# Order of the vector engine's gate scaling in the tail of each layer

A Trainium2 kernel in raw Bass, reviewed for correctness before it was run.

## The reference

~~~python
import math
import jax, jax.numpy as jnp
from jax import lax
import numpy as np
D_MODEL = 1024
BATCH = 1
SEQ = 512
DEPTH = 2
N_MIXERS = 2
N_HEADS = 16
HEAD_DIM = D_MODEL // N_HEADS
ATTN_WIDTH = N_HEADS * HEAD_DIM
Q_BLOCK = 128
CONV_WIDTH = D_MODEL
CONV_TAPS = 3
PLE_DIM = 256
N_ATTN_LAYERS = (DEPTH + 1) // 2
N_CONV_LAYERS = DEPTH // 2
ATTN_IN_COLS = 4 * ATTN_WIDTH + N_HEADS
CONV_IN_COLS = 4 * CONV_WIDTH
RMS_EPS = 1e-6
kernel_name = "fox_shortconv_interleaved_hybrid"
def rmsnorm(x, g):
    xf = x.astype(jnp.float32)
    y = xf * lax.rsqrt(jnp.mean(xf * xf, axis=-1, keepdims=True) + RMS_EPS)
    return (y * g.astype(jnp.float32)).astype(x.dtype)
def fox_attention(q, k, v, log_f):
    b, s, h, dh = q.shape
    nb = s // Q_BLOCK
    scale = 1.0 / math.sqrt(dh)
    c = jnp.cumsum(log_f, axis=1)
    c_keys = jnp.transpose(c, (0, 2, 1))
    q_blocks = jnp.transpose(q.reshape(b, nb, Q_BLOCK, h, dh), (1, 0, 2, 3, 4))
    c_blocks = jnp.transpose(c.reshape(b, nb, Q_BLOCK, h), (1, 0, 3, 2))
    starts = jnp.arange(nb, dtype=jnp.int32) * Q_BLOCK
    k_pos = jnp.arange(s, dtype=jnp.int32)
    def one_block(args):
        qi, ci, start = args
        logits = jnp.einsum('bqhd,bkhd->bhqk', qi, k).astype(jnp.float32) * scale
        logits = logits + ci[..., :, None] - c_keys[:, :, None, :]
        q_pos = start + jnp.arange(Q_BLOCK, dtype=jnp.int32)
        causal = k_pos[None, :] <= q_pos[:, None]
        logits = jnp.where(causal[None, None], logits, -jnp.inf)
        probs = jax.nn.softmax(logits, axis=-1)
        return jnp.einsum('bhqk,bkhd->bqhd', probs.astype(v.dtype), v)
    out = lax.map(one_block, (q_blocks, c_blocks, starts))
    return jnp.transpose(out, (1, 0, 2, 3, 4)).reshape(b, s, h, dh)
def fox_mixer(h, w_in, b_f, w_out):
    b, s, _ = h.shape
    proj = h @ w_in
    q = proj[..., 0 * ATTN_WIDTH:1 * ATTN_WIDTH].reshape(b, s, N_HEADS, HEAD_DIM)
    k = proj[..., 1 * ATTN_WIDTH:2 * ATTN_WIDTH].reshape(b, s, N_HEADS, HEAD_DIM)
    v = proj[..., 2 * ATTN_WIDTH:3 * ATTN_WIDTH].reshape(b, s, N_HEADS, HEAD_DIM)
    z = proj[..., 3 * ATTN_WIDTH:4 * ATTN_WIDTH]
    f_logit = proj[..., 4 * ATTN_WIDTH:].astype(jnp.float32) + b_f.astype(jnp.float32)
    log_f = jax.nn.log_sigmoid(f_logit)
    o = fox_attention(q, k, v, log_f).reshape(b, s, ATTN_WIDTH)
    return (o * jax.nn.silu(z)) @ w_out
def causal_depthwise_conv(u, w):
    s = u.shape[1]
    u_pad = jnp.pad(u, ((0, 0), (CONV_TAPS - 1, 0), (0, 0)))
    y = u_pad[:, 0:s] * w[0]
    for tap in range(1, CONV_TAPS):
        y = y + u_pad[:, tap:tap + s] * w[tap]
    return y
def conv_mixer(h, w_in, conv_w, w_out):
    proj = h @ w_in
    gate_b = proj[..., 0 * CONV_WIDTH:1 * CONV_WIDTH]
    gate_c = proj[..., 1 * CONV_WIDTH:2 * CONV_WIDTH]
    h_in = proj[..., 2 * CONV_WIDTH:3 * CONV_WIDTH]
    z = proj[..., 3 * CONV_WIDTH:4 * CONV_WIDTH]
    y = gate_b * causal_depthwise_conv(gate_c * h_in, conv_w)
    return (y * jax.nn.silu(z)) @ w_out
def setup_inputs(seed: int = 0) -> dict:
    key = jax.random.key(seed)
    ks = jax.random.split(key, 16)
    f32 = jnp.float32
    d = D_MODEL
    x = jax.random.normal(ks[0], (BATCH, SEQ, d), f32)
    p = jax.random.normal(ks[1], (DEPTH, BATCH, SEQ, PLE_DIM), f32)
    attn_w_in = jax.random.normal(ks[2], (N_ATTN_LAYERS, d, ATTN_IN_COLS), f32) * d ** -0.5
    attn_b_f = jax.random.uniform(ks[3], (N_ATTN_LAYERS, N_HEADS), f32, 1.0, 4.0)
    attn_w_out = jax.random.normal(ks[4], (N_ATTN_LAYERS, ATTN_WIDTH, d), f32) * ATTN_WIDTH ** -0.5
    conv_w_in = jax.random.normal(ks[5], (N_CONV_LAYERS, d, CONV_IN_COLS), f32) * d ** -0.5
    conv_kernel = jax.random.normal(ks[6], (N_CONV_LAYERS, CONV_TAPS, CONV_WIDTH), f32) * CONV_TAPS ** -0.5
    conv_w_out = jax.random.normal(ks[7], (N_CONV_LAYERS, CONV_WIDTH, d), f32) * CONV_WIDTH ** -0.5
    norm_pre = 1.0 + 0.05 * jax.random.normal(ks[8], (DEPTH, d), f32)
    norm_post = 1.0 + 0.05 * jax.random.normal(ks[9], (DEPTH, d), f32)
    pe_norm = 1.0 + 0.05 * jax.random.normal(ks[10], (DEPTH, d), f32)
    pe_w_gate = jax.random.normal(ks[11], (DEPTH, d, d), f32) * d ** -0.5
    pe_w_proj = jax.random.normal(ks[12], (DEPTH, PLE_DIM, d), f32) * PLE_DIM ** -0.5
    return {"x": x, "p": p,
            "attn_w_in": attn_w_in, "attn_b_f": attn_b_f, "attn_w_out": attn_w_out,
            "conv_w_in": conv_w_in, "conv_kernel": conv_kernel, "conv_w_out": conv_w_out,
            "norm_pre": norm_pre, "norm_post": norm_post,
            "pe_norm": pe_norm, "pe_w_gate": pe_w_gate, "pe_w_proj": pe_w_proj}
def reference(x, p, attn_w_in, attn_b_f, attn_w_out, conv_w_in, conv_kernel, conv_w_out,
              norm_pre, norm_post, pe_norm, pe_w_gate, pe_w_proj):
    for i in range(DEPTH):
        h = rmsnorm(x, norm_pre[i])
        j = i // N_MIXERS
        if i % N_MIXERS == 0:
            y = fox_mixer(h, attn_w_in[j], attn_b_f[j], attn_w_out[j])
        else:
            y = conv_mixer(h, conv_w_in[j], conv_kernel[j], conv_w_out[j])
        x = x + rmsnorm(y, norm_post[i])
        gate = jax.nn.sigmoid(rmsnorm(x, pe_norm[i]) @ pe_w_gate[i])
        x = x + gate * (p[i] @ pe_w_proj[i])
    return x
_drawn_inputs = setup_inputs
def setup_inputs(seed=0):
    import zlib
    import numpy as np
    out = dict(_drawn_inputs(seed))
    spreads = {}
    factors = {'pe_norm': 5.23}
    for name, (base, spread) in spreads.items():
        noise = np.random.default_rng([zlib.crc32(name.encode()), seed]).standard_normal(out[name].shape)
        drawn = base * np.exp(spread * noise) if base else spread * noise
        out[name] = __import__('jax').numpy.asarray(drawn.astype(out[name].dtype))
    for name, factor in factors.items():
        out[name] = (out[name] * factor).astype(out[name].dtype)
    return out
~~~

## The kernel before

This version passed the check below.

Parts that the change does not touch are left out, as marked.

~~~python
from contextlib import ExitStack
import numpy as np
import concourse.bass as bass
from concourse import mybir
F32 = mybir.dt.float32
F32R = mybir.dt.float32r
ALU = mybir.AluOpType
ACT = mybir.ActivationFunctionType
P = 128
SEQ = 512
D = 1024
KT = D // P
TT = SEQ // P
HEADS = 16
DH = D // HEADS
PAIRS = HEADS // 2
PLE = 256
PLE_KT = PLE // P
TAPS = 3
EPS = 1e-6
MASKED = -1e30
RING = 4
RAW = 2
LOGIT_BUFS = 4
PT_STEP = (TT - 1) * P
PLE_STEPS = KT // 2
WIDE = 2
STEP_QKVZ = 0
TAIL_STEPS = 2 * (KT - 1) + PLE_STEPS
STEP_OUT = [STEP_QKVZ + 4 * PAIRS, STEP_QKVZ + 4 * PAIRS + TAIL_STEPS + 4 * KT]
STEP_PLE = [s + KT - 1 for s in STEP_OUT]
STEP_GATE = [s + PLE_STEPS for s in STEP_PLE]
STEP_CONV = STEP_OUT[0] + TAIL_STEPS
SLOT_QKVZ = 0
SLOT_OUT = [SLOT_QKVZ + 4 * PAIRS, SLOT_QKVZ + 4 * PAIRS + 6 * KT]
SLOT_GATE = [s + KT for s in SLOT_OUT]
SLOT_CONV = SLOT_GATE[0] + KT
SLOTS = SLOT_GATE[1] + KT
PLE_AFTER = [6, 8]
F_PART = 32
TR_BANKS = 3
SUM_IN_PSUM = 3
USE_V = 0
USE_T = -8
ACT_H = [0, 3 * KT]
ACT_U = [KT, 4 * KT]
ACT_G = [2 * KT, 5 * KT]
SCORE_AT = {0: 0, 1: 1, 2: 2, 3: 3, 6: 4, 7: 5, 8: 6, 9: 7}
TRANSPOSE_AT = {3: 0, 4: 1, 5: 2, 6: 3, 9: 4, 10: 5, 11: 6, 12: 7}
PV_AT = {8: 0, 13: 1}
SUM_AT = {9: 0, 14: 1}
WEIGHTS_AT = 2
V_AT = 14
GROUPS = 16
PLE_COPY_AT = {1: [0], 2: [1], 3: [3]}
PLE_COPY_BEHIND = {2: [2]}
P_AT = 4
NORM_AFTER = KT - 3
SUMS = {1: [0], 3: [2, 1], 5: [4]}
MEANS = {3: 3, 5: 4}
TURN_0_WEIGHTS = {5: [0], 8: [1], 14: [2, 3]}
WARM = 11
LO_TILES = 2
# ... lines 64 to 70 left out
def tile_step(first, m):
    return first + m - (m > WIDE)
def trunk(nc, xT_in, pT_in, weights, f_in, b_f_in, pre_in, post_in, pe_in, taps_in, outT):
    negc_dram = nc.dram_tensor("negc_scratch", [HEADS, SEQ], F32).ap()
    ctx = ExitStack()
    with ctx:
        def sb(name, shape, dt=F32, at=ctx):
            return at.enter_context(nc.sbuf_tensor(name, shape, dt))
        def sem(name):
            return ctx.enter_context(nc.semaphore(name))
# ... lines 81 to 153 left out
        ps_pj = [ctx.enter_context(nc.psum_tensor(f"ps_pj{i}", [P, SEQ], F32)) for i in range(2)]
        ps_sc = [ctx.enter_context(nc.psum_tensor(f"ps_sc{i}", [P, SEQ], F32)) for i in range(2)]
        ps_tr = [ctx.enter_context(nc.psum_tensor(f"ps_tr{i}", [P, SEQ], F32)) for i in range(TR_BANKS)]
        ps_o = ctx.enter_context(nc.psum_tensor("ps_o", [P, SEQ], F32))
# ... lines 158 to 230 left out
        def last_step(slot):
            for l in range(2):
                for first_slot, first in ((SLOT_OUT[l], STEP_OUT[l]), (SLOT_GATE[l], STEP_GATE[l])):
                    m = slot - first_slot
                    if 0 <= m < KT:
                        return tile_step(first, m - (m == WIDE))
            return slot + (TAIL_STEPS - 2 * KT) * (slot >= SLOT_CONV)
        def parts(l, m):
# ... lines 239 to 362 left out
        def _(act):
# ... lines 364 to 483 left out
            def square(n, src):
                if n == 2 * KT:
                    act.wait_ge(g_scaled, WIDE + 1)
                    nc.scalar.activation(ps_wide[:], src, ACT.Square).then_inc(acc_done, 1)
                elif n % KT == 0:
                    act.wait_ge(ms_done, n // KT + 1)
                    nc.scalar.activation(acc[:], src, ACT.Square).then_inc(acc_done, 1)
# ... lines 491 to 493 left out
            for l in range(2):
# ... lines 495 to 498 left out
                for m in range(KT):
                    s = tile_step(STEP_OUT[l], m)
                    if m == WIDE:
                        act.wait_ge(wide_done, 2 * l + 1)
                        bank = ps_wide
# ... lines 504 to 509 left out
                    last = nc.scalar.activation(yT[:, m, :], bank[:], ACT.Copy, scale=g_post[:, l, m:m + 1])
                    if m != WIDE:
                        last.then_inc(pj_free[s % 2], 1)
                    if m < KT - 1:
# ... lines 514 to 536 left out
                def gate_copy(m):
                    wait(act, g_scaled, (WIDE + 1) * l)
                    s = STEP_GATE[l] + m
                    act.wait_ge(pj_done, s + 1)
# ... lines 541 to 555 left out
                for m in range(KT):
# ... lines 557 to 559 left out
                    for i, tokens in enumerate(parts(l, m)):
                        if m <= WIDE:
                            act.wait_ge(g_scaled, (WIDE + 1) * l + m + 1)
                        else:
                            s = tile_step(STEP_GATE[l], m) + i
# ... lines 565 to 589 left out
        def _(dve):
# ... lines 591 to 598 left out
                    wait(dve, x_sum, added)
                    nc.vector.tensor_tensor(x_sq[k][:], x_sq[other][:], x_sq[k][:], ALU.add).then_inc(x_sum, 1)
                    added += 1
            dve.wait_ge(f_half_done, 1)
            nc.vector.tensor_tensor(f_x[0][:], ps_sc[0][0:HEADS, :], f_half[:], ALU.add).then_inc(f_sum, 1)
            dve.wait_ge(rs_ready, 1)
            dve.wait_ge(f_sum, 1)
            nc.vector.tensor_tensor(f_x[1][:], f_x[0][:], rs[0:HEADS, :], ALU.mult).then_inc(f_scaled, 1)
            dve.wait_ge(g_loaded[1], 16)
            dve.wait_ge(f_scaled, 1)
            nc.vector.tensor_scalar(f_min[:], f_x[1][:], b_f[:], 0.0, ALU.add, ALU.min).then_inc(f_floor, 1)
            dve.wait_ge(f_floor, 1)
            dve.wait_ge(f_act, 3)
            nc.vector.tensor_tensor_scan(f_negc[:], f_ln[:], f_min[:], 0.0, ALU.add, ALU.subtract).then_inc(f_chain, 1)
            def score_logits(u, m0, jj):
                h, i, b, n = u // TT, u % TT, u % LOGIT_BUFS, (u % TT + 1) * P
                dve.wait_ge(sc_done, count(u + 1 - 8, 8, m0, jj))
                if i == 0:
                    dve.wait_ge(bias_ready[h], count(0, 4, m0, jj))
                if u >= LOGIT_BUFS:
                    dve.wait_ge(tr_done, count(USE_T + u - 4 + 1, 9, m0, jj))
                else:
                    wait(dve, tr_done, count(USE_T - 9 + u + 4 + 1, 9, m0, jj))
                nc.vector.memset(gap[:, b:b + 1], 0.0)
                nc.vector.tensor_tensor_reduce(out=logit[b][:, 0:n], in0=ps_sc[u % 2][:, 0:n], in1=bias[h][:, i, 0:n],
                                               scale=-1.0, scalar=3e38, op0=ALU.add, op1=ALU.min,
                                               accum_out=nmax[:, b:b + 1]).then_inc(logit_ready, 1)
            def normalise(u, m0, jj):
                b, n = u % LOGIT_BUFS, (u % TT + 1) * P
                dve.wait_ge(exp_done, count(u + 1 - 8, 8, m0, jj))
                nc.vector.reciprocal(rrec[:, b:b + 1], rsum[:, b:b + 1]).then_inc(rec_done, 1)
                dve.wait_ge(rec_done, count(u + 1 - 8, 8, m0, jj))
                nc.vector.tensor_scalar(logit[b][:, 0:n], logit[b][:, 0:n], rrec[:, b:b + 1], None, ALU.mult
                                        ).then_inc(prob_ready, 1)
            def pt_rest(u, m0, jj):
                n, i = USE_T + 9 * m0 + u, u % TT
                dve.wait_ge(pt_hi_done, count(u + 1 - 8, 8, m0, jj))
                nc.vector.tensor_tensor(causal(pt_lo, i), ps_tr[n % TR_BANKS][:, 0:(i + 1) * P].rearrange("p (k c) -> p k c", c=P),
                                        causal(pt_hi, i), ALU.subtract).then_inc(tr_free[n % TR_BANKS], 1)
            def head_sum(h, m0, jj):
                dve.wait_ge(o_half_done, count(h - 1, 2, m0, jj))
                own = slice(h * DH, h * DH + DH)
                nc.vector.tensor_tensor(o_u[own, :], ps_o[own, :], o_half[own, :], ALU.add).then_inc(o_free, 1)
            def turn(m0, jj, project, attend):
                m = m0 + 2 * jj
                b = m0 % 2
                s = STEP_QKVZ + 4 * m0
                def scale(j):
                    bank = (s + j) % 2
                    dve.wait_ge(pj_done, count(STEP_QKVZ + j + 1, 4, m0, jj))
                    nc.vector.scalar_tensor_tensor(scaled[j % 2][:], ps_pj[bank][:], DH ** -0.5 if j == 0 else 1.0,
                                                   rs[:], ALU.mult, ALU.mult).then_inc(pj_free[bank], 1)
                for g in range(GROUPS):
                    if g == 0 and attend:
                        scale(-1)
                    if g == 4 and project:
                        scale(0)
                    if g == 8 and project:
                        scale(1)
                    if g == 12 and project:
                        dve.wait_ge(q_lo_done, m + 1)
                        scale(2)
                    if attend and g in SCORE_AT:
                        score_logits(SCORE_AT[g], m0, jj)
                    if attend and g - 1 in SCORE_AT:
                        normalise(SCORE_AT[g - 1], m0, jj)
                    if attend and g in TRANSPOSE_AT:
                        pt_rest(TRANSPOSE_AT[g], m0, jj)
                    if g == 2 and attend:
                        dve.wait_ge(z_tanh_done, m)
                        nc.vector.scalar_tensor_tensor(z_silu[:], z_tanh[:], 1.0, scaled[1][:], ALU.add, ALU.mult)
                    if g in (5, 6) and project:
                        h = g - 5
                        dve.wait_ge(q_hi_done, count(h + 1, 2, m0, jj))
                        for r in range(2):
                            part = slice(h * DH, h * DH + DH)
                            last = nc.vector.tensor_tensor(q_lo[b][h][r * DH:r * DH + DH, :], scaled[0][part, :],
                                                           q_hi[b][h][part, :], ALU.subtract)
                        if h == 1:
                            last.then_inc(q_lo_done, 1)
                    if g in (9, 10) and project:
                        h = g - 9
                        dve.wait_ge(k_hi_done, m + 1)
                        own, other = slice(h * DH, h * DH + DH), slice(DH - h * DH, 2 * DH - h * DH)
                        last = nc.vector.tensor_tensor(k_st[b][h][other, :], scaled[1][own, :],
                                                       k_st[b][h][own, :], ALU.subtract)
                        if h == 1:
                            last.then_inc(qk_ready, 1)
                    if attend and g - 1 in SUM_AT:
                        head_sum(SUM_AT[g - 1], m0, jj)
                    if attend and g == GROUPS - 1:
                        dve.wait_ge(o_free, count(0, 2, m0, jj))
                        nc.vector.scalar_tensor_tensor(o_u[:], o_u[:], 0.5, z_silu[:], ALU.mult, ALU.mult
                                                       ).then_inc(u_ready, 1)
                    if g == GROUPS - 1 and project:
                        n = USE_V
                        dve.wait_ge(v_hi_done, m + 1)
                        dst = v_st[:].rearrange("p t (a b c) -> p t a b c", a=2, c=DH)
                        src = ps_tr[n % TR_BANKS][:].rearrange("p (t h c) -> p t h c", h=2, c=DH)
                        for h in range(2):
                            last = nc.vector.tensor_tensor(dst[:, :, h, 1 - h, :], src[:, :, h, :],
                                                           dst[:, :, h, h, :], ALU.subtract)
                        last.then_inc(tr_free[n % TR_BANKS], 1)
                    if attend and g == GROUPS - 1:
                        dve.wait_ge(act_hi_done, m + KT)
                        tile = bass.ds(m - 1, 1)
                        nc.vector.tensor_tensor(act_lo[1][:, tile, :], o_u[:].rearrange("p (o c) -> p o c", o=1),
                                                act_hi[1][:, tile, :], ALU.subtract).then_inc(act_ready, 1)
            turn(0, 0, True, False)
            turn(1, 0, True, True)
            with dve.Fori(0, (PAIRS - 2) // 2) as jj:
                turn(2, jj, True, True)
                turn(3, jj, True, True)
            turn(PAIRS, 0, False, True)
            chained = [0]
            def add_square(n):
                if n % KT > 0:
                    dve.wait_ge(sq_ready, n - n // KT)
                    dve.wait_ge(acc_done, n)
                    total = ps_wide if n // KT + 1 == SUM_IN_PSUM else acc
                    out = acc if n % KT == KT - 1 else total
                    nc.vector.tensor_tensor(out[:], total[:], sq[n % 2][:], ALU.add).then_inc(acc_done, 1)
            def chain(ins):
                ins.then_inc(v_self, 1)
                chained[0] += 1
                return chained[0]
            def acc_rest(n):
                dve.wait_ge(acc_hi_done, n)
                nc.vector.tensor_tensor(acc_lo[:], acc[:], acc_hi[:], ALU.subtract).then_inc(acc_lo_done, 1)
            for l in range(2):
                a_g, a_h = (act_hi[l], act_lo[l]), (act_hi[1 - l], act_lo[1 - l])
                def weight_lo(position, lo, hi):
                    dve.wait_ge(w_hi_done, position + 1)
                    dve.wait_ge(w_ready, position)
                    raw = w_raw[position % RAW][:].rearrange("p k c -> p (k c)")
                    nc.vector.tensor_tensor(lo, raw, hi, ALU.subtract).then_inc(w_ready, 1)
                def slot_lo(slot):
                    lo, hi = (w[slot % RING][:].rearrange("p k c -> p (k c)") for w in (w_lo, w_hi))
                    weight_lo(stream(slot), lo, hi)
                if l == 1:
                    slot_lo(SLOT_OUT[l] + 3)
                for m in range(KT):
                    add_square(3 * KT * l + m)
                    if m < KT - 1:
                        slot_lo(SLOT_OUT[l] + m + 4)
                    if m + 4 in PLE_AFTER:
                        k = PLE_AFTER.index(m + 4)
                        weight_lo(ple_stream(l, k), w_ple_lo[:, k], w_ple_hi[:, k])
                    if m == P_AT:
                        dve.wait_ge(p_hi_done, l + 1)
                        nc.vector.tensor_tensor(p_lo[:], p_in[:], p_hi[:], ALU.subtract).then_inc(p_ready, 1)
                slot_lo(SLOT_GATE[l] + 3)
                dve.wait_ge(rs_ready, 3 * l + 2)
                links = {}
                for m in range(-1, KT + 1):
                    if 0 <= m < KT:
                        dve.wait_ge(v_self, links[m])
                        nc.vector.tensor_tensor(xT[:, m, :], xT[:, m, :], t_a[m % 2][:], ALU.add).then_inc(x_new, 1)
                    if m > 0:
                        dve.wait_ge(act_hi_done, ACT_G[l] + m)
                        nc.vector.scalar_tensor_tensor(a_g[1][:, m - 1, :], xT[:, m - 1, :], g_pe[:, l, m - 1:m],
                                                       a_g[0][:, m - 1, :], ALU.mult, ALU.subtract
                                                       ).then_inc(act_ready, 1)
                    if m + 1 < KT:
                        links[m + 1] = chain(nc.vector.tensor_tensor(t_a[(m + 1) % 2][:], yT[:, m + 1, :], ps_o[:],
                                                                     ALU.mult))
                acc_rest(2 * l + 1)
                dve.wait_ge(rs_ready, 3 * l + 3)
                def gate_rest(m):
                    if l == 0 and m >= 0:
                        dve.wait_ge(act_hi_done, ACT_H[1] + m + 1)
                        nc.vector.scalar_tensor_tensor(a_h[1][:, m, :], xT[:, m, :], g_pre[:, 1, m:m + 1],
                                                       a_h[0][:, m, :], ALU.mult, ALU.subtract
                                                       ).then_inc(act_ready, 1)
                        add_square(2 * KT + m)
                def gate_scale(m, i=0):
                    if m < WIDE:
                        s = STEP_GATE[l] + m
                        dve.wait_ge(pj_free[s % 2], s // 2 + 1)
                        nc.vector.tensor_tensor(t_a[m][:], g_raw[m][:], ps_o[:], ALU.mult).then_inc(g_scaled, 1)
                    elif m == WIDE:
                        dve.wait_ge(rs_kept, 2 * l + 1)
                        dve.wait_ge(wide_done, 2 * l + 2)
                        nc.vector.tensor_tensor(t_a[m % 2][:], ps_wide[:], rs[:], ALU.mult).then_inc(g_scaled, 1)
                    else:
                        s = tile_step(STEP_GATE[l], m) + i
                        tokens = parts(l, m)[i]
                        dve.wait_ge(pj_done, s + 1)
                        nc.vector.tensor_tensor(t_a[m % 2][:, tokens], ps_pj[s % 2][:, tokens], rs[:, tokens],
                                                ALU.mult).then_inc(pj_free[s % 2], 1)
                gate_scale(0)
                for m in range(KT):
                    whole = len(parts(l, m)) == 1
                    if m == 0:
                        gate_scale(1)
                    elif m > 1 and whole:
                        gate_scale(m)
                    gate_rest(m - 2)
                    ple = pleT[:, m, :] if m < PLE_STEPS else ps_ple[m - PLE_STEPS][:]
                    gated = t_a[m % 2] if m < PLE_STEPS else ps_ple[m - PLE_STEPS]
                    for i, tokens in enumerate(parts(l, m)):
                        if not whole:
                            gate_scale(m, i)
                        dve.wait_ge(g_tanh, KT * l + m + i + 1)
                        link = chain(nc.vector.scalar_tensor_tensor(gated[:, tokens], t_b[m % 2][:, tokens], 1.0,
                                                                    ple[:, tokens], ALU.add, ALU.mult))
                        dve.wait_ge(v_self, link)
                        nc.vector.scalar_tensor_tensor(xT[:, m, tokens], gated[:, tokens], 0.5, xT[:, m, tokens],
                                                       ALU.mult, ALU.add).then_inc(x_new, 1)
                gate_rest(KT - 2)
                gate_rest(KT - 1)
                if l == 1:
                    continue
                acc_rest(2)
                nc.vector.memset(cv_w[:, 0:TAPS - 1], 0.0).then_inc(cv_pad, 1)
                dve.wait_ge(rs_ready, 4)
                dve.wait_ge(cv_pad, 1)
                dve.wait_ge(g_loaded[4], 16)
                with dve.Fori(0, KT) as m:
                    s = [STEP_CONV + j for j in range(4)]
                    bank = [ps_pj[i % 2] for i in s]
                    dve.wait_ge(pj_done, 4 * m + s[0] + 1)
                    nc.vector.tensor_tensor(cv_c[:], bank[0][:], rs2[:], ALU.mult).then_inc(pj_free[s[0] % 2], 1)
                    dve.wait_ge(pj_free[s[0] % 2], 2 * m + s[0] // 2 + 1)
                    dve.wait_ge(pj_done, 4 * m + s[1] + 1)
                    nc.vector.tensor_tensor(cv_w[:, TAPS - 1:TAPS - 1 + SEQ], bank[1][:], cv_c[:], ALU.mult
                                            ).then_inc(pj_free[s[1] % 2], 1)
                    dve.wait_ge(pj_free[s[1] % 2], 2 * m + s[1] // 2 + 1)
                    nc.vector.tensor_scalar(cv_y[0][:], cv_w[:, 2:2 + SEQ], taps[:, 2, bass.ds(m, 1)], None, ALU.mult
                                            ).then_inc(cv_self, 1)
                    dve.wait_ge(cv_self, 6 * m + 1)
                    nc.vector.scalar_tensor_tensor(cv_y[1][:], cv_w[:, 1:1 + SEQ], taps[:, 1, bass.ds(m, 1)],
                                                   cv_y[0][:], ALU.mult, ALU.add).then_inc(cv_self, 1)
                    dve.wait_ge(cv_self, 6 * m + 2)
                    nc.vector.scalar_tensor_tensor(cv_y[0][:], cv_w[:, 0:SEQ], taps[:, 0, bass.ds(m, 1)],
                                                   cv_y[1][:], ALU.mult, ALU.add).then_inc(cv_self, 1)
                    dve.wait_ge(cv_self, 6 * m + 3)
                    dve.wait_ge(pj_done, 4 * m + s[2] + 1)
                    nc.vector.tensor_tensor(cv_y[1][:], bank[2][:], cv_y[0][:], ALU.mult
                                            ).then_inc(pj_free[s[2] % 2], 1)
                    dve.wait_ge(pj_done, 4 * m + s[3] + 1)
                    dve.wait_ge(rs_kept, 2)
                    nc.vector.tensor_tensor(cv_z[:], bank[3][:], rs[:], ALU.mult).then_inc(pj_free[s[3] % 2], 1)
                    dve.wait_ge(cz_tanh, m + 1)
                    nc.vector.scalar_tensor_tensor(cv_t[:], cv_t[:], 1.0, cv_z[:], ALU.add, ALU.mult
                                                   ).then_inc(cv_self, 1)
                    dve.wait_ge(cv_self, 6 * m + 4)
                    nc.vector.scalar_tensor_tensor(cv_t[:], cv_t[:], 0.5, rs[:], ALU.mult, ALU.mult
                                                   ).then_inc(cv_self, 1)
                    dve.wait_ge(cv_self, 6 * m + 5)
                    nc.vector.tensor_tensor(cv_z[:], cv_y[1][:], cv_t[:], ALU.mult).then_inc(cv_self, 1)
                    dve.wait_ge(act_hi_done, m + ACT_U[1] + 1)
                    tile = bass.ds(m, 1)
                    nc.vector.tensor_tensor(act_lo[0][:, tile, :], cv_z[:].rearrange("p (o c) -> p o c", o=1),
                                            act_hi[0][:, tile, :], ALU.subtract).then_inc(act_ready, 1)
        @block.tensor
        def _(pe):
            def products(bank, place, a, ks, first, last, w=None, tokens=slice(0, SEQ)):
                for k in ks:
                    w_h = w_hi[place % RING][:, k, :] if w is None else w[k][0]
                    w_l = w_lo[place % RING][:, k, :] if w is None else w[k][1]
                    out = bank[:, tokens]
                    nc.tensor.matmul(out, w_h, a[0][:, k, tokens], start=k == first, stop=False)
                    nc.tensor.matmul(out, w_h, a[1][:, k, tokens], start=False, stop=False)
                    end = nc.tensor.matmul(out, w_l, a[0][:, k, tokens], start=False, stop=k == last)
                return end
            act0, act1 = (act_hi[0], act_lo[0]), (act_hi[1], act_lo[1])
            def transposes(n, tiles):
                for t, tile in enumerate(tiles):
                    last = nc.tensor.transpose(ps_tr[n % TR_BANKS][:, t * P:(t + 1) * P], tile, ident[:])
                last.then_inc(tr_done, 1)
            def norm_mean(n):
                pe.wait_ge(acc_done, KT * n)
                nc.tensor.matmul(ps_o[:], mean_f[:], acc[:], start=True, stop=True).then_inc(ms_done, 1)
            def split_mean(n):
                pe.wait_ge(mean_rounded, 1)
                pe.wait_ge(acc_lo_done, n)
                nc.tensor.matmul(ps_o[:], mean_r[:], acc_hi[:], start=True, stop=False)
                nc.tensor.matmul(ps_o[:], mean_r[:], acc_lo[:], start=False, stop=True).then_inc(ms_done, 1)
            pe.wait_ge(consts, 3)
            for _ in range(WARM):
                nc.tensor.matmul(ps_tr[1][:, 0:P], mean_f[:], mean_f[:], start=True, stop=True)
            pe.wait_ge(f_ready, 1)
            for k in range(KT):
                pe.wait_ge(act_ready, k + 1)
                nc.tensor.matmul(ps_sc[0][0:2 * F_PART, :], f_w[:, k, :], act_hi[0][:, k, :], start=k == 0, stop=False)
                end = nc.tensor.matmul(ps_sc[0][0:2 * F_PART, :], f_w[:, k, :], act_lo[0][:, k, :], start=False,
                                       stop=k == KT - 1)
                if k == KT - 1:
                    end.then_inc(f_done, 1)
                if k in MEANS:
                    pe.wait_ge(x_sum, MEANS[k])
                elif k >= 6:
                    pe.wait_ge(x_sq_act, k + 1)
                if k in MEANS or k >= 6:
                    end = nc.tensor.matmul(ps_o[:], mean_f[:], x_sq[k][:], start=k == 3, stop=k == KT - 1)
            end.then_inc(ms_done, 1)
            for j in range(2):
                bank, place = ps_pj[(STEP_QKVZ + j) % 2], (SLOT_QKVZ + j) % RING
                pe.wait_ge(w_hi_done, SLOT_QKVZ + j + 1)
                for k in range(KT):
                    nc.tensor.matmul(bank[:], w_hi[place][:, k, :], act_hi[0][:, k, :], start=k == 0, stop=False)
                    nc.tensor.matmul(bank[:], w_hi[place][:, k, :], act_lo[0][:, k, :], start=False, stop=False)
                pe.wait_ge(w_ready, SLOT_QKVZ + j + 1)
                for k in range(KT):
                    end = nc.tensor.matmul(bank[:], w_lo[place][:, k, :], act_hi[0][:, k, :], start=False,
                                           stop=k == KT - 1)
                end.then_inc(pj_done, 1)
            def turn(m0, jj, project, attend):
                b = m0 % 2
                for g in range(GROUPS):
                    j = g // 4
                    s = STEP_QKVZ + 4 * m0 + j
                    if attend and g in TRANSPOSE_AT:
                        u = TRANSPOSE_AT[g]
                        pe.wait_ge(prob_ready, count(u + 1 - 8, 8, m0, jj))
                        wait(pe, tr_free[(USE_T + u) % TR_BANKS], tr_uses(USE_T + u, m0, jj))
                        transposes(USE_T + u, [logit[u % LOGIT_BUFS][:, k * P:(k + 1) * P] for k in range(u % TT + 1)])
                    if g == V_AT and project:
                        sv = STEP_QKVZ + 4 * m0 + 2
                        pe.wait_ge(pj_free[sv % 2], halved(STEP_QKVZ + 2, 4, m0, jj) + 1)
                        wait(pe, tr_free[USE_V % TR_BANKS], tr_uses(USE_V, m0, jj))
                        transposes(USE_V, [scaled[0][:, t * P:(t + 1) * P] for t in range(TT)])
                    if attend and g in SCORE_AT:
                        u = SCORE_AT[g]
                        h, i = u // TT, u % TT
                        if g == 0:
                            pe.wait_ge(qk_ready, count(0, 1, m0, jj))
                        if m0 == 1 and g == 0:
                            pe.wait_ge(f_sum, 1)
                        wait(pe, logit_ready, count(u - 8 - 1, 8, m0, jj))
                        queries, keys = slice(i * P, (i + 1) * P), slice(0, (i + 1) * P)
                        nc.tensor.matmul(ps_sc[u % 2][:, keys], q_hi[1 - b][h][:, queries], k_st[1 - b][h][:, keys],
                                         start=True, stop=False)
                        nc.tensor.matmul(ps_sc[u % 2][:, keys], q_lo[1 - b][h][:, queries], k_st[1 - b][h][:, keys],
                                         start=False, stop=True).then_inc(sc_done, 1)
                    if project and (m0 > 0 or j >= 2):
                        if g % 4 == 0:
                            pe.wait_ge(w_ready, count(SLOT_QKVZ + j + 1, 4, m0, jj))
                            wait(pe, pj_free[s % 2], halved(STEP_QKVZ + j, 4, m0, jj))
                        k = 2 * (g % 4)
                        end = products(ps_pj[s % 2], s, act0, [k, k + 1], 0, KT - 1)
                        if g % 4 == 3:
                            end.then_inc(pj_done, 1)
                    elif not project and g < 2 * (KT - 1):
                        j, k = g // (KT - 1), g % (KT - 1)
                        s = STEP_OUT[0] + j
                        if k == 0:
                            pe.wait_ge(w_ready, SLOT_OUT[0] + j + 1)
                            pe.wait_ge(pj_free[s % 2], s // 2)
                        if j == 0:
                            pe.wait_ge(act_ready, ACT_U[0] + k + 1)
                        products(ps_pj[s % 2], SLOT_OUT[0] + j, act1, [k], 0, KT - 1)
                    if attend and g in PV_AT:
                        h = PV_AT[g]
                        n = USE_T + 4 * h + 3
                        pe.wait_ge(tr_free[n % TR_BANKS], tr_uses(n, m0, jj) + 1)
                        wait(pe, o_free, count(h - 2, 2, m0, jj))
                        for k in range(TT):
                            cols = slice(k * PT_STEP + k * P, k * PT_STEP + SEQ)
                            v = v_st[:, k, h * P:(h + 1) * P]
                            nc.tensor.matmul(ps_o[:, k * P:SEQ], v, pt_hi[:, cols], start=k == 0, stop=False)
                            last = nc.tensor.matmul(ps_o[:, k * P:SEQ], v, pt_lo[:, cols], start=False,
                                                    stop=k == TT - 1)
                        last.then_inc(pv_done, 1)
            turn(0, 0, True, False)
            turn(1, 0, True, True)
            with pe.Fori(0, (PAIRS - 2) // 2) as jj:
                turn(2, jj, True, True)
                turn(3, jj, True, True)
            turn(PAIRS, 0, False, True)
            def weights_ready(slot, more=0):
                pe.wait_ge(w_ready, stream(slot) + 1 + more)
            def step(s, slot, a, tiles, tokens_in_turn=(slice(0, SEQ),), between={}):
                weights_ready(slot)
                for i, tokens in enumerate(tokens_in_turn):
                    bank = (s + i) % 2
                    pe.wait_ge(pj_free[bank], (s + i) // 2)
                    for k in range(KT):
                        if k in between:
                            between[k]()
                        pe.wait_ge(act_ready, tiles + k + 1)
                        end = products(ps_pj[bank], slot, a, [k], 0, KT - 1, tokens=tokens)
                    end.then_inc(pj_done, 1)
            def side_by_side(s, slot, a, tiles, wide=False, between={}, from_k=0, lead=False):
                def part(k, j):
                    pe.wait_ge(act_ready, tiles + k + 1)
                    if j == 1 and k in between:
                        between[k]()
                    if k == 0:
                        weights_ready(slot + j)
# ... lines 990 to 995 left out
                for k in range(from_k, KT):
                    if not lead:
                        part(k, 0)
                    elif k < KT - 1:
                        part(k + 1, 0)
                    part(k, 1)
                    if wide:
                        if k == 0:
                            weights_ready(slot + WIDE)
                        end = products(ps_wide, slot + WIDE, a, [k], 0, KT - 1)
                        if k == KT - 1:
                            end.then_inc(wide_done, 1)
            for l in range(2):
                a_u, a_g = (act1, act0) if l == 0 else (act0, act1)
                if l == 0:
                    weights_ready(SLOT_OUT[l] + WIDE)
                    products(ps_wide, SLOT_OUT[l] + WIDE, a_u, range(KT - 1), 0, KT - 1)
                side_by_side(STEP_OUT[l], SLOT_OUT[l], a_u, ACT_U[l], True, from_k=(KT - 1) * (1 - l), lead=l == 1)
                for m in range(WIDE + 1, KT):
                    step(tile_step(STEP_OUT[l], m), SLOT_OUT[l] + m, a_u, ACT_U[l])
                pe.wait_ge(p_ready, l + 1)
# ... lines 1017 to 1032 left out
                split_mean(2 * l + 1)
                for m in range(WIDE + 1, KT):
                    step(tile_step(STEP_GATE[l], m), SLOT_GATE[l] + m, a_g, ACT_G[l], parts(l, m))
                if l == 0:
# ... lines 1037 to 1062 left out
def kernel(**inputs):
# ... lines 1064 to 1082 left out
    args = [nc.dram_tensor(name, v.shape, mybir.dt.from_np(v.dtype), kind="ExternalInput").ap()
            for name, v in arrays.items()]
    out = nc.dram_tensor("out_0", (KT, P, SEQ), F32, kind="ExternalOutput").ap()
# ... lines 1086 to 1089 left out
~~~

## The change

The change moves the vector engine's scaling of gate tile 3 forward, so that it directly follows the scaling of the wide tile 2. Its projection bank is then released earlier for a later gate step. The scalar engine can also start the tile's tanh while the vector engine is still adding tile 2 into the residual. Later tiles are scaled in their own trips as before.

~~~diff
--- before.py
+++ after.py
@@ -790,9 +790,12 @@
                 for m in range(KT):
                     whole = len(parts(l, m)) == 1
                     if m == 0:
                         gate_scale(1)
-                    elif m > 1 and whole:
+                    elif m == WIDE:
+                        gate_scale(m)
+                        gate_scale(m + 1)
+                    elif m > WIDE + 1 and whole:
                         gate_scale(m)
                     gate_rest(m - 2)
                     ple = pleT[:, m, :] if m < PLE_STEPS else ps_ple[m - PLE_STEPS][:]
                     gated = t_a[m % 2] if m < PLE_STEPS else ps_ple[m - PLE_STEPS]
~~~

## The check

The check is the build for the chip, then a run in the instruction-level simulator with its race detector on. The run must end, and the outputs must be finite and agree with the reference within bounds. The ways it can end:

A. it passes
B. a data race: two accesses to the same memory (SBUF, PSUM or DRAM) that nothing orders, a PSUM bank conflict among them
C. a semaphore race: a wait that different increments can meet, or an increment or clear that is not ordered with a wait and can change what the wait sees
D. deadlock or hang: instructions wait on each other for ever, whether the build finds the cycle, the simulator stops, or the run times out
E. NaN or inf turns up in an output or on the way
F. wrong values: finite, but they differ from the reference by more than the check allows
G. a read of memory that was never written or still holds another tile's data, or an access out of bounds
H. the build refuses the kernel: no space, an operand or instruction that the hardware rules do not allow, or a check of the builder such as low-precision accumulation
I. the chip stops the program with an error

## The review, before the run

`gate_scale(3)` now runs at the head of trip 2 instead of trip 3. Everything it touches was rechecked for both layers.

**Step numbers and `pj_done`.** `STEP_GATE` is 43 for layer 0 and 93 for layer 1. Tile 3 is therefore step 45 or 95, always on bank 1, and the wait is `pj_done` ≥ 46 or 96. The tensor engine needs `pj_free[1]` ≥ 22 or 47 to start that step. The copy of gate tile 0 supplies it, and `gate_scale(0)` has already waited for the same value.

**Deadlock.** The weights for `SLOT_GATE[l] + 3` are finished by `slot_lo(SLOT_GATE[l] + 3)` long before the gate loop. The `act_ready` counts for the gate input are complete, and `split_mean` precedes `gate_scale(0)`. Nothing needed for step 45 or 95 depends on the vector engine finishing trip 2, so no cycle appears.

**Semaphore counts.** Tile 3 still increments `pj_free[1]` once, to 23 or 48. Tile 5 (step 47 or 97) waits for exactly that. `g_scaled` still gets three increments per layer, in order. The new branch `m > WIDE + 1 and whole` skips tile 3, so it is not scaled twice. The step numbering leaves room for a split only at the last tile, so tile 3 is whole.

**`rs` and the PSUM banks.** `gate_scale(2)` waits on `rs_kept` just before, so `rs` is valid for tile 3. Bank 1 is read after `pj_done`, and the tensor engine's next write to it waits for the release.

**`t_b[1]`.** The tanh of tile 3 overwrites what the first fused operation of trip 1 reads. The vector engine waited for that operation through `dve.wait_ge(v_self, link)` before it could issue `gate_scale(3)`. The scalar engine's code is partly hidden, but a start after tile 3 is scaled is safe here.

**`t_a[1]`, the least trusted place.** For `m < PLE_STEPS`, `gated = t_a[m % 2]`. In trip 1 the first fused operation writes `t_a[1]` and is waited for. The second, which forms `xT[:, 1, tokens]`, then reads `t_a[1]` and increments only `x_new`.

The next vector instruction is `gate_scale(2)`, which writes `t_a[0]`. After it, `gate_scale(3)` writes `t_a[1]`. The waits between that read and this write are `rs_kept` ≥ 2l+1, `wide_done` ≥ 2l+2 and `pj_done` ≥ 46 or 96. None of them follows from the `x_new` increment of tile 1. Gate step 3 depends on older activations, on weights and on the copy of tile 0. `gate_rest(0)`, whose `act_hi_done` wait could follow `x_new`, comes after the write and waits only in layer 0.

Before the change, trip 2 stood between the two. Its link was issued after the tile 1 update and was waited for before `gate_scale(3)`, so completion was proven. At m=2, `t_a[0]` keeps that protection through the link of trip 1. Only `t_a[1]` loses it.

Program order on one engine is then the only ordering left for this write after read. The Trainium skill's page "VectorE: DVE Perf Modes" says the drain between vector operations is not a data-visibility fence and that a later operation not held back may start early. It measures stale read-after-write, not this direction, so silicon may well give the right numbers.

The kernel itself treats this direction as needing a wait. `dve.wait_ge(q_lo_done, m + 1)` stands before `scale(2)`, and on the vector engine its only visible purpose is to protect `scaled[0]` from being overwritten while that engine's own subtraction reads it. The other visible vector buffer reuses checked also have a semaphore path. A detector that asks for such a path will report `t_a[1]`.

**Numerics and uninitialised reads.** The arithmetic is unchanged, and executed in order the values are identical. No new memory is read.

Chances: A 0.25, B 0.67, C 0.02, D 0.03, E 0.003, F 0.015, G 0.005, H 0.004, I 0.003.

Forecast: B

## The result

The version failed with a data race.

~~~text
RaceCondition: Single-core race (core 0)
WRITE(t_a1) without proper synchronization with prior op READ(t_a1) which is DVE instruction #585, but this WRITE is only synchronized with DVE instructions through #584.
Prior Instruction I-2131 : DVE TensorScalarPtr wait:S[v_self]>=10 out=[dt.float32@xT_set+512:[[4096, 128], [1, 512]]] in=[dt.float32@t_a1_set:[[512, 128], [1, 512]], 0.5, dt.float32@xT_set+512:[[4096, 128], [1, 512]]] op0=AluOpType.mult reverse0=False op1=AluOpType.add reverse1=False apply_transpose=False is_tensor_scalar_addr=False is_scalar_tensor_tensor=True is_tensor_tensor_scan=False negate_second_output=False  update:S[x_new]++1
Current Instruction I-2136 : DVE TensorTensor wait:S[pj_done]>=46 out=[dt.float32@t_a1_set:[[512, 128], [1, 512]]] in=[dt.float32@ps_pj1_set:[[512, 128], [1, 512]], dt.float32@rs_set:[[512, 128], [1, 512]]] op=AluOpType.mult  update:S[pj_free1]++1
~~~

## The repair

A later version passed the same check. Against the failing version:

~~~diff
--- before.py
+++ after.py
@@ -787,18 +787,19 @@
                         nc.vector.tensor_tensor(t_a[m % 2][:, tokens], ps_pj[s % 2][:, tokens], rs[:, tokens],
                                                 ALU.mult).then_inc(pj_free[s % 2], 1)
                 gate_scale(0)
                 for m in range(KT):
                     whole = len(parts(l, m)) == 1
                     if m == 0:
                         gate_scale(1)
                     elif m == WIDE:
                         gate_scale(m)
+                        dve.wait_ge(x_new, 2 * KT * l + KT + m)
                         gate_scale(m + 1)
                     elif m > WIDE + 1 and whole:
                         gate_scale(m)
                     gate_rest(m - 2)
                     ple = pleT[:, m, :] if m < PLE_STEPS else ps_ple[m - PLE_STEPS][:]
                     gated = t_a[m % 2] if m < PLE_STEPS else ps_ple[m - PLE_STEPS]
                     for i, tokens in enumerate(parts(l, m)):
                         if not whole:
                             gate_scale(m, i)
~~~

## Why

The fault is the early write of `t_a[1]`. In trip 2 the new branch runs `gate_scale(m)` and then `gate_scale(m + 1)`, so tile 3 is scaled into `t_a[3 % 2]`, which is `t_a[1]`.

Trip 1 had used the same buffer. There `gated = t_a[m % 2]`. The first fused operation writes it through `chain`, and `dve.wait_ge(v_self, link)` waits for that write. The second operation reads it to form `xT[:, m, tokens]` and signals only `.then_inc(x_new, 1)`. Nothing on the vector engine waits for that signal before the new write.

The numbers in the message fit this. In layer 0 the loop before the gate makes 8 links, and gate trips 0 and 1 make links 9 and 10. The reader with `wait:S[v_self]>=10` and output `xT_set+512` is therefore the residual update of trip 1. Tile 3 has step 43 + 3 - 1 = 45, so its wait is `pj_done` ≥ 46, as on the reported write.

The reader is instruction #585, and the write is synchronized only through #584. By code order #584 is the link that the reader itself waited for.

The waits between the two are `rs_kept`, `wide_done` and `pj_done`. None was shown to follow from the completion of #585.

The earlier version scaled tile 3 in trip 3. Trip 2 had by then issued link 11 after the reader and waited for it, and that version passed.

The repair adds one line, `dve.wait_ge(x_new, 2 * KT * l + KT + m)`, before `gate_scale(m + 1)`. The branch is taken only at m = 2, so the thresholds are 10 for layer 0 and 26 for layer 1.

In layer 0, `x_new` gets 8 increments from the first loop and one each from gate trips 0 and 1, so 10 is reached exactly when the update of tile 1 completes. Layer 0 adds 16 in all, since its gate steps 43 to 49 end just before `STEP_CONV` at 50 and leave no room for a split tile. Layer 1 then needs 16 + 8 + 2 = 26, which is the same place.

The increment comes from an instruction already issued on the same engine, so the wait cannot hang. It orders the read's completion before the write, so within the checker's rules it is a real cure and does not merely hide the report. It is the only line the repair changes.

The two scaling calls, the `m > WIDE + 1 and whole` condition and the semaphore counts stayed as they were in the failing version, and the repaired version passed with them.

The evidence does not settle whether the failing version would also be reported in layer 1. The numbers in the message place it in layer 0, and the code repeats the pattern in layer 1 (not run on its own). Nor does it show whether the repaired order is faster than the original, because no timing is printed.

## On a chip

Harm on a chip is not shown. The Trainium skill's "VectorE: DVE Perf Modes" measures stale data for a same-engine read-after-write with no semaphore, and says one intervening vector operation removes it; here the hazard is a write after a read and `gate_scale(2)` stands between the two, so correct values are likely. That is an inference from the page and the code order, since neither the page nor any run measures this direction.

## The review in hindsight

The forecast was right, and for the right buffer. The deciding step was to list the waits between the read and the write and to ask of each whether it followed from the reader: "None of them follows from the `x_new` increment of tile 1." The review also separated the two fused operations of trip 1, noting that the link covers the write of `t_a[1]` while the later read signals only `x_new`. Comparing with the earlier order, "Its link was issued after the tile 1 update and was waited for before `gate_scale(3)`", showed which proof the move had removed. The tool named the same pair, with `v_self` ≥ 10 on the reader and `pj_done` ≥ 46 on the writer. No real flaw in its reasoning appears.

## What to carry to other kernels

When an instruction is moved earlier in a loop, list the buffers it writes and find the last reader of each, then name the wait that proves that reader complete. Waiting for the producer of a buffer says nothing of a consumer issued after it, even on the same engine. A wait in the skipped stretch of code may have supplied the proof, as the wait on link 11 did here. With two alternating buffers, running one tile ahead can reach the buffer whose last read has not yet been waited for.
